# A change to a kernel

A Trainium2 kernel in raw Bass. Each change is traced through the code before it is run; then its result is given, and at the end why.

## The inputs

From the reference program:

~~~python
D_MODEL = 1024
BATCH = 1
SEQ = 256
DEPTH = 2
GRID_W = 64
CTX_LEN = 256
ATTN_HEADS = 4
ATTN_HEAD_DIM = 64
ATTN_V_DIM = 2 * ATTN_HEAD_DIM
ATTN_WIDTH = ATTN_HEADS * ATTN_V_DIM
CONV_WIDTH = D_MODEL // 4
CONV_K = 3
POOL_WIDTH = D_MODEL // 4
POOL_WINDOWS = (2, 4, 8, 16)
POOL_GROUPS = len(POOL_WINDOWS)
POOL_GROUP_DIM = POOL_WIDTH // POOL_GROUPS
MIX_WIDTH = ATTN_WIDTH + CONV_WIDTH + POOL_WIDTH
D_FF = 2816
ROPE_BASE = 10000.0
Q_BLOCK = 128
N_MOD = 9
EPS = 1e-6
COL_SIZES = (ATTN_WIDTH, ATTN_WIDTH, ATTN_WIDTH, CONV_WIDTH, CONV_WIDTH, CONV_WIDTH, POOL_WIDTH)
COL_SPLITS = tuple(int(v) for v in np.cumsum(COL_SIZES)[:-1])
IN_COLS = sum(COL_SIZES)
kernel_name = "hymba_diffattn_conv_pool_macaron_dit"
_drawn_inputs = setup_inputs
def setup_inputs(seed: int = 0) -> dict:
    key = jax.random.key(seed)
    ks = jax.random.split(key, 20)
    def n(k, shape, s):
        return jax.random.normal(k, shape, jnp.float32) * s
    return {
        "x": n(ks[0], (BATCH, SEQ, D_MODEL), 1.0),
        "c": n(ks[1], (BATCH, D_MODEL), 1.0),
        "ctx": n(ks[2], (BATCH, CTX_LEN, D_MODEL), 1.0),
        "c_ctx": n(ks[3], (D_MODEL,), 1.0),
        "norm_w": 1.0 + n(ks[4], (DEPTH, 3, D_MODEL), 0.1),
        "w_mod": n(ks[5], (DEPTH, D_MODEL, N_MOD * D_MODEL), 0.5 * D_MODEL ** -0.5),
        "b_mod": n(ks[6], (DEPTH, N_MOD * D_MODEL), 0.02),
        "ffn1_w_gu": n(ks[7], (DEPTH, D_MODEL, 2 * D_FF), D_MODEL ** -0.5),
        "ffn1_w_down": n(ks[8], (DEPTH, D_FF, D_MODEL), D_FF ** -0.5),
        "ffn2_w_gu": n(ks[9], (DEPTH, D_MODEL, 2 * D_FF), D_MODEL ** -0.5),
        "ffn2_w_down": n(ks[10], (DEPTH, D_FF, D_MODEL), D_FF ** -0.5),
        "w_in": n(ks[11], (DEPTH, D_MODEL, IN_COLS), D_MODEL ** -0.5),
        "w_out": n(ks[12], (DEPTH, MIX_WIDTH, D_MODEL), MIX_WIDTH ** -0.5),
        "q_norm_w": 1.0 + n(ks[13], (DEPTH, ATTN_HEAD_DIM), 0.1),
        "k_norm_w": 1.0 + n(ks[14], (DEPTH, ATTN_HEAD_DIM), 0.1),
        "lambda_qk": n(ks[15], (DEPTH, 4, ATTN_HEAD_DIM), 0.1),
        "subln_w": 1.0 + n(ks[16], (DEPTH, ATTN_V_DIM), 0.1),
        "conv_w": n(ks[17], (DEPTH, CONV_K, CONV_WIDTH), CONV_K ** -0.5),
        "pool_w": n(ks[18], (DEPTH, POOL_GROUPS, POOL_GROUP_DIM, POOL_GROUP_DIM), POOL_GROUP_DIM ** -0.5),
        "pool_scale": 1.0 + n(ks[19], (DEPTH, POOL_WIDTH), 0.1),
    }
def setup_inputs(seed=0):
    import zlib
    import numpy as np
    out = dict(_drawn_inputs(seed))
    spreads = {}
    factors = {'q_norm_w': 5.227, 'k_norm_w': 5.438, 'lambda_qk': 8.0, 'pool_scale': 3.214}
    for name, (base, spread) in spreads.items():
        noise = np.random.default_rng([zlib.crc32(name.encode()), seed]).standard_normal(out[name].shape)
        drawn = base * np.exp(spread * noise) if base else spread * noise
        out[name] = __import__('jax').numpy.asarray(drawn.astype(out[name].dtype))
    for name, factor in factors.items():
        out[name] = (out[name] * factor).astype(out[name].dtype)
    return out
~~~

## The kernel

This version passes the check below. Parts that the changes do not touch are left out, as marked.

~~~python
import math
from contextlib import ExitStack
import numpy as np
import concourse.bass as bass
from concourse import mybir
from concourse.alu_op_type import AluOpType as ALU
F32, F32R = mybir.dt.float32, mybir.dt.float32r
ACT = mybir.ActivationFunctionType
AX = mybir.AxisListType
P = 128
D = 1024
DC = D // P
S = 256
T = 2 * S
DEPTH = 2
F_FF = 2816
FC = F_FF // P
H = 4
DH = 64
N_MOD = 9
EPS = 1e-6
WINDOWS = (2, 4, 8, 16)
GRID_W = 64
PADW = 8
PW = S + 2 * PADW
TILES = 8
BLK = TILES * P
RING = 5
SPL = 4
GU = 2 * FC
DN = FC
HALF = DN // 2
QKB, CB, VB, OB = 8, 8, 4, 8
VQ = QKB
CQ = VQ + VB
OQ = CQ + CB
STEPS = 2 * CB
C_SLOTS = (6, 7, 0, 1, 2, 3, 4, 5)
TAIL_CHUNKS = (6, 7, 4, 5, 0, 1, 2, 3)
FFN = GU + DN
MIX = VB + QKB + CB + OB
PER_LAYER = 2 * FFN + MIX
NB = DEPTH * PER_LAYER
HN = D // 2
PAIRS = DC // 2
KQ = DC // 2
UNITS = DEPTH * N_MOD * 2
UC = HN // P * 2
STATS_WITHIN = ({3: (4, 0), 5: (4, 3), 6: (4, 4)}, {3: (4, 0), 6: (1, 3), 7: (4, 5)})
STATS_BEHIND = ({3: (1,), 4: (2,), 5: (), 6: (5,), 7: (6,)}, {3: (1,), 4: (2,), 5: (), 6: (4,), 7: (6,)})
NORM_FROM, WIDE_FROM = 3, 18
START_UNITS = 4
X_PARTS = 4
WARM = 9
# ... lines 55 to 73 stand in the diff
HALVES_DN = 5
DN_BANKS = ((0, 1, 2, 3), (4, 6, 7, 5))
FIRST = 3
FIRST_BANKS = ((0, 1, 2), (0, 1, 2), (5, 6, 7), (0, 1, 2), (0, 1, 2), (0, 1, 2))
STAT_BANK = (4, 3, 4, 3, 3, 4)
OUT_BANKS = ((4, 5, 6, 7), (0, 1, 2, 3))
TAIL = 4
XW = S + 2
COLS = {}
_at = 0
for _name, _n in (("c", DC * 2), ("norm_w", DEPTH * 3 * DC * 2), ("b_mod", DEPTH * N_MOD * DC * 2),
                  ("eps", 1), ("sel", 2), ("ones", P),
                  ("qw", DEPTH), ("kw", DEPTH), ("subln", DEPTH), ("conv", DEPTH * 2 * 3),
                  ("pscale", DEPTH * 2),
                  ("cos", S), ("sin", S), ("rcnt", 2 * S), ("halves", P),
                  ("ident", P), ("poolw", DEPTH * 2 * P)):
    COLS[_name] = (_at, _n)
    _at += _n
NCOL = _at
EARLY = COLS["qw"][0]
NLAM = DEPTH * 4 * DH
def program(nc, wstream, wmod, cols, x_t, out):
    with ExitStack() as ctx:
        def sb(name, shape, dt=F32):
            return ctx.enter_context(nc.sbuf_tensor(name, shape, dt))
        def sem(name):
            return ctx.enter_context(nc.semaphore(name))
        cb = sb("cb", [P, 2, D])
        ring = ExitStack()
        raw = ring.enter_context(nc.sbuf_tensor("raw", [P, RING, BLK], F32))
        ring.close()
        wlo = sb("wlo", [P, RING, TILES, P], F32R)
        whi = sb("whi", [P, SPL, TILES, P], F32R)
        h = sb("h", [P, DC, T])
        xh = sb("xh", [P, DC, T], F32R)
        xl = sb("xl", [P, DC, T], F32R)
        xh32 = xh[:, :, :].bitcast(F32)
        wm = sb("wm", [P, 2, 2, HN])
        K = sb("K", [P, NCOL])
        cs = sb("cs", [P, DC * 2])
        modc = sb("modc", [P, DEPTH * N_MOD, DC, 2])
        acol = sb("acol", [P, DEPTH * 3, DC, 2])
        gcol = sb("gcol", [P, DEPTH * 3, DC, 2])
        lamc = sb("lamc", [P, DEPTH, 8])
        qws = sb("qws", [P, 16])
        sb("align", [P, P + 64])
        heads = ExitStack()
        qh = heads.enter_context(nc.sbuf_tensor("qh", [P, 3, T], F32R))
        kh = heads.enter_context(nc.sbuf_tensor("kh", [P, 4, T], F32R))
        heads.close()
        shared_a = sb("shared_a", [P, 3 * T])
        products = shared_a[:, 0:D]
        sq = shared_a[:, 0:2 * T].rearrange("p (a t) -> p a t", a=2)
        ssq = shared_a[:, 2 * T:3 * T]
        shared_b = sb("shared_b", [P, 4 * T])
        sil = shared_b[:, 0:2 * T].rearrange("p (a t) -> p a t", a=2)
        af = shared_b[:, 2 * T:4 * T].rearrange("p (a t) -> p a t", a=2)
        lnv = shared_b[:, 0:T]
# ... lines 132 to 237 left out
        mod_col = sem("mod_col")
# ... lines 239 to 385 left out
        def sums_at(f, j):
            return int(j in SECOND[f])
# ... lines 388 to 395 left out
        def unit_steps(u):
            return 2 * PAIRS * (u - START_UNITS)
# ... lines 398 to 401 left out
        def _(sp):
            sp.dma_start(K[:, 0:EARLY], cols[:, 0:EARLY]).then_inc(cols_in, 16)
            xs, k = x_t.rearrange("(c p) t -> p c t", p=P), DC // X_PARTS
            for i in range(X_PARTS):
                sp.dma_start(h[:, k * i:k * (i + 1), :], xs[:, k * i:k * (i + 1), :]).then_inc(x_in[i], 16)
            def load(n):
                sp.dma_start(raw[:, n % RING, :], wstream[n]).then_inc(raw_in[n % RING], 16)
            def start_piece(d):
                sp.dma_start(wm0[:, d, :, :], wmod[2 * d:2 * d + 2].rearrange("r p n -> p r n")).then_inc(wm0_in[d], 16)
            load(0)
            start_piece(0)
            start_piece(1)
            load(1)
            start_piece(2)
            start_piece(3)
            load(2)
            for d in range(4, DC):
                start_piece(d)
            load(3)
            sp.dma_start(K[:, EARLY:NCOL], cols[:, EARLY:NCOL]).then_inc(cols2_in, 16)
            sp.dma_start(lamk[:, :], cols[:, NCOL:NCOL + NLAM]).then_inc(lam_in, 16)
            load(4)
            sp.dma_start(cb[:, :, :].rearrange("p v k -> p (v k)"), cols[:, NCOL + NLAM:NCOL + NLAM + 2 * D])\
                .then_inc(cb_in, 16)
            for n in range(RING, NB):
                sp.wait_ge(block_done, n - RING + 1)
                load(n)
            for d in range(DC):
                sp.wait_ge(h_done, h_count(5, d, 0))
                sp.dma_start(out[d * P:(d + 1) * P, :], h[:, d, 0:S]).then_inc(out_sem, 16)
            sp.wait_ge(out_sem, 16 * DC)
        @block.gpsimd
        def _(pool):
            u0 = START_UNITS * PAIRS
            pool.wait_ge(wm0_in[DC - 1], 16)
            for c in range(2):
                pool.dma_start(wm[:, c, :, :].rearrange("p a n -> p (a n)"), wmod[u0 + c]).then_inc(wm_in[c], 16)
            def loads(a, b):
                with pool.Fori(a, b) as i:
                    for c in range(2):
                        pool.wait_ge(wm_used, i * 2 + (c - 1 - u0))
                        pool.dma_start(wm[:, c, :, :].rearrange("p a n -> p (a n)"),
                                       wmod[bass.ds(i * 2 + c, 1)].rearrange("a p n -> p (a n)"))\
                            .then_inc(wm_in[c], 16)
            def zeros(l):
                pool.wait_ge(evac, EV[l] + 1)
                pool.memset(cu[:, :, :, :], 0.0)
                pool.memset(pad0[:, :, :], 0.0)
                pool.memset(pad1[:, :, :], 0.0).then_inc(pads_zero, 1)
                pool.wait_ge(pooled_done, 2 * l + 1)
                pool.memset(pad0[:, :, :], 0.0)
                pool.memset(pad1[:, :, :], 0.0).then_inc(pads_zero, 1)
            def conv_pool_low(l):
                w = ntile(l)
                for k, c in enumerate(TAIL_CHUNKS[:4]):
                    if l == 1 and k == 0:
                        continue
                    pool.wait_ge(ch_done, 4 * l + k + 1)
                    pool.tensor_tensor(xl[:, c, 0:w], cx[:, c, 0:w], xh32[:, c, 0:w], ALU.subtract)\
                        .then_inc(cl_done, 1)
            after_mix = (LATE_UNIT + 1) * PAIRS // 2 + 1
# ... lines 463 to 471 stand in the diff
            def split(n):
                act.wait_ge(raw_in[n % RING], 16 * (n // RING + 1))
                if n >= SPL:
                    act.wait_ge(block_done, n - SPL + 1)
                act.activation(whi[:, n % SPL, :, :].rearrange("p a b -> p (a b)"), raw[:, n % RING, :], ACT.Copy)\
                    .then_inc(hi_done, 1)
            def split_next(n):
                if n + SPL < NB:
                    split(n + SPL)
            def silu(f, j, n0, w):
                act.wait_ge(block_done, n0 + 2 * j + 2)
                if FC * f + j >= 2:
                    act.wait_ge(mul_done, FC * f + j - 1)
                act.activation(sil[:, j % 2, 0:w], ps[:, gu_bank(f, 2 * j), 0:w], ACT.Silu).then_inc(silu_done, 1)
            def hidden_high(f, j):
                act.wait_ge(mul_done, FC * f + j + 1)
                if f < 3:
                    act.wait_ge(product3, sevens_until(f))
                    act.activation(ah[:, j * T:(j + 1) * T], hid[:, j * T:(j + 1) * T], ACT.Copy).then_inc(ah_done, 1)
                    return
                act.activation(hidden_last[:, j, 0, :], af[:, j % 2, 0:S], ACT.Copy).then_inc(ah_done, 1)
            def x_sums_high():
                for k in range(4):
                    act.wait_ge(tsum_done, 4 * x_sums[0] + k + 1)
                    act.activation(thi[:, k, :, :, :], t32[:, k, :, :, :], ACT.Copy).then_inc(thi_done, 1)
                x_sums[0] += 1
            def weight_sums_high(f, j, n):
                k = seventh(f, j)
                split(n)
                act.wait_ge(wsum_done, 4 * k + 2)
                split(n + 1)
                act.wait_ge(wsum_done, 4 * k + 4)
                a = sums_at(f, j)
                act.activation(shis[a][:, :, :, :].rearrange("p k c n -> p (k c n)"),
                               s32s[a][:, :, :].rearrange("p k n -> p (k n)"), ACT.Copy).then_inc(shi_done, 1)
            def first_copy(f, j):
                k = seventh(f, j)
                if k >= 2:
                    act.wait_ge(two_done, k - 1)
                act.wait_ge(product1, k + 1)
                act.activation(firsts[:, k % 2, :], ps[:, seven_banks(f, j)[2], S:T], ACT.Copy).then_inc(s1_done, 1)
            def silu_seven(f, j):
                k = seventh(f, j)
                act.wait_ge(mul_done, FC * f + j - 1)
                halves = sil[:, j % 2, :].rearrange("p (s h t) -> p s h t", s=2, h=2)
                act.wait_ge(gate_a, k + 1)
                act.activation(halves[:, :, 0, :], ups[:, 0:S].rearrange("p (s t) -> p s t", s=2), ACT.Silu)\
                    .then_inc(silu_a, 1)
                act.wait_ge(gate_b, k + 1)
                act.activation(halves[:, :, 1, :], two_ups[:, S:T].rearrange("p (s t) -> p s t", s=2), ACT.Silu)\
                    .then_inc(silu_done, 1)
            def ffn(l, st):
                f = 2 * l + (st == 2)
                n0 = PER_LAYER * l + (0 if st == 0 else FFN + MIX)
                m = 3 * l + st
                w = width(m)
                for j in range(FC):
                    n = n0 + 2 * j
# ... lines 530 to 533 left out
                    if f == 0 and j == 1:
                        act.wait_ge(cb_in, 16)
                        act.activation(cb[:, :, :], cb[:, :, :], ACT.Silu).then_inc(cb_done, 1)
# ... lines 537 to 647 left out
            def mixer(l):
# ... lines 649 to 732 left out
                        act.wait_ge(qk_used, 8 * (l + 1))
                    act.activation(rq[:, g % 2, :], lnk[:, :], ACT.Exp, scale=-0.5).then_inc(orstd, 1)
                def chunk_high(k):
                    c = TAIL_CHUNKS[k]
                    act.wait_ge(y_done, 4 * l + k + 1)
                    act.activation(xh[:, c, 0:w], cx[:, c, 0:w], ACT.Copy).then_inc(ch_done, 1)
                def tile_high(t):
                    act.wait_ge(os_done, TB[l] + t + 1)
                    act.activation(xh[:, 0:H, t * P:(t + 1) * P], of[:, t, :, :], ACT.Copy).then_inc(yh_done, 1)
                split_next(n0 + VQ)
                if l == 0:
                    head_high(QKB - 2)
                lnexp(QKB - 1)
                split_next(n0 + VQ + 1)
                if l == 0:
                    head_high(QKB - 1)
                unit_exp(0)
                split_next(n0 + VQ + 2)
                unit_exp(1)
                act.wait_ge(block_done, n0 + CQ)
                for t in sorted(range(4), key=value_copied):
                    act.activation(vt[:, t, :], ps[:, 4 + t, :], ACT.Copy).then_inc(evac, 1)
                split_next(n0 + VQ + 3)
                unit_exp(2)
                for p in range(1, STEPS):
                    if p % 2 == 0:
                        conv_out(p // 2 - 1)
                    if p - 1 < len(us) and not (l == 1 and p == len(us) - 2):
                        unit_copy(p - 1)
                    if p == STEPS - 1:
                        act.wait_ge(x_free, l + 1)
                        chunk_high(0)
                        chunk_high(1)
                    for t, e in enumerate(ENDS[l]):
                        if l == 1 and p == e + 2:
                            tile_copy(t)
                            tile_square(t)
                        if l == 0 and p == e + 3:
                            tile_square(t)
                        if p == e + 4:
                            tile_rstd(t, p)
                    if p % 2 == 0:
                        split_next(n0 + CQ + p // 2 - 1)
                    if l == 1 and p == len(us) - 3:
                        unit_copy(p)
                    if p + 2 < len(us):
                        unit_exp(p + 2)
                chunk_high(2)
                conv_out(CB - 1)
                tile_high(0)
                tile_high(1)
                split_next(n0 + OQ - 1)
                chunk_high(3)
                for t in range(2, NT[l]):
                    tile_high(t)
                m = 3 * l + 2
                if l == 0:
                    for d in range(JOINT):
                        split_next(n0 + OQ + d)
                        square(m, d)
                    boundary(m, n0 + OQ + OB)
                else:
                    act.wait_ge(mod_col, UNITS)
                    act.activation(xh_last[:, :, S:XW], modc[:, N_MOD + 6, :, :], ACT.Copy).then_inc(shift_hi, 1)
                    for d in range(DC):
                        split_next(n0 + OQ + d)
                        high_last(d)
                        square(m, d)
                    act.wait_ge(stat_done, stat_count(m, 0))
                    act.activation(lnv[:, 0:S], ps[:, STAT_BANK[m], 0:S], ACT.Ln, bias=col("eps"), scale=1.0 / D)\
                        .then_inc(ln_done, 1)
                    act.wait_ge(ln_done, 2 * m + 1)
                    act.activation(rstd_last, lnv[:, 0:S], ACT.Exp, scale=-0.5).then_inc(rstd_done, 1)
            act.wait_ge(cols_in, 16)
            act.activation(cs[:, :], col("c", 0, DC * 2), ACT.Silu).then_inc(cs_done, 1)
            ln_exp_tables()
            for d in range(DC):
                square(0, d)
            def start_rows(d):
                act.wait_ge(rows_done, d + 1)
                if d >= 2:
                    act.wait_ge(start_turned, d - 1)
                act.activation(wm0_rows[:, d % 2, :], ps[:, ROWS_BANKS[d % 2], 0:EARLY_MODS * P], ACT.Copy)\
                    .then_inc(rows_out, 1)
            def start_high(d):
                high(0, 0, d)
                high(0, 1, d)
            split(0)
            act.wait_ge(stat_done, stat_count(0, 0))
            act.activation(lnv[:, :], ps[:, STAT_BANK[0], :], ACT.Ln, bias=col("eps"), scale=1.0 / D)\
                .then_inc(ln_done, 2)
            act.wait_ge(ln_done, 2)
            act.activation(rstd[:, :], lnv[:, :], ACT.Exp, scale=-0.5).then_inc(rstd_done, 2)
            start_rows(0)
            start_high(0)
            start_rows(1)
            start_high(1)
            split(1)
            start_rows(2)
            start_high(2)
            start_rows(3)
            split(2)
            start_high(3)
            start_rows(4)
            for d in range(4, DC):
                if d + 1 < DC:
                    start_rows(d + 1)
                start_high(d)
                if d == DC - 2:
                    split(3)
            for l in range(DEPTH):
                ffn(l, 0)
                mixer(l)
                if l == 0:
                    ffn(l, 2)
            ffn_last()
        @block.vector
        def _(dve):
            dve.memset(modc[:, X_ONLY // 2:, :, 1], 0.0)
            steps = [0]
            def own(ins):
                steps[0] += 1
                ins.then_inc(dve_step, 1)
                dve.wait_ge(dve_step, steps[0])
            def split(n):
                dve.wait_ge(hi_done, n + 1)
                dve.tensor_tensor(wlo[:, n % RING, :, :].rearrange("p a b -> p (a b)"), raw[:, n % RING, :],
                                  whi[:, n % SPL, :, :].rearrange("p a b -> p (a b)").bitcast(F32), ALU.subtract)\
                    .then_inc(lo_done, 1)
            def split_next(n):
                if n + SPL < NB:
                    split(n + SPL)
            def mod_pair(u, p, junk=products):
                n = unit_steps(u) + 2 * p
                if n == 0:
                    dve.wait_ge(cb_done, 1)
                dve.wait_ge(wm_in[p % 2], 16 * (((u - START_UNITS) * PAIRS + p) // 2 + 1))
                flat = modc[:, :, :, :].rearrange("p a b c -> p (a b c)")
# ... lines 871 to 877 stand in the diff
                dve.sem_inc(wm_used, 1)
            def mod_columns(u0, n):
                flat = modc[:, :, :, :].rearrange("p a b c -> p (a b c)")[:, u0 * UC:(u0 + n) * UC]
                dve.tensor_tensor(flat, flat, col("b_mod", u0 * UC, n * UC), ALU.add).then_inc(mod_col, n)
            def hidden(f, j, w):
                dve.wait_ge(silu_done, FC * f + j + 1)
                dve.tensor_tensor(hid[:, j * T:j * T + w], sil[:, j % 2, 0:w], ps[:, gu_bank(f, 2 * j + 1), 0:w],
                                  ALU.mult).then_inc(mul_done, 1)
            def hidden_low(f, j):
                dve.wait_ge(ah_done, FC * f + j + 1)
                if f < 3:
                    dst = slice(j * T, (j + 1) * T)
                    dve.tensor_tensor(al[:, dst], hid[:, dst], ah[:, dst].bitcast(F32), ALU.subtract).then_inc(al_done, 1)
                    return
                dve.tensor_tensor(hidden_last[:, j, 1, :], af[:, j % 2, 0:S], hidden_last[:, j, 0, :].bitcast(F32),
                                  ALU.subtract).then_inc(al_done, 1)
            def x_whole():
                for c in range(0, DC, 2):
                    dve.tensor_tensor(x32[:, c:c + 2, :, :, :].rearrange("p c s h t -> p (c s h t)"),
                                      xh32[:, c:c + 2, :].rearrange("p c t -> p (c t)"),
                                      xl[:, c:c + 2, :].bitcast(F32).rearrange("p c t -> p (c t)"), ALU.add)\
                        .then_inc(x_sum, 1)
            def x_sums(g):
                def quarter(c, h):
                    return x32[:, c:c + KQ, :, h, :].rearrange("p c s t -> p (c s) t")
                def token_sum(i):
                    return t32[:, i, :, :, :].rearrange("p c s t -> p (c s) t")
                b11, b12, b21, b22 = quarter(0, 0), quarter(0, 1), quarter(KQ, 0), quarter(KQ, 1)
                dve.wait_ge(x_sum, 4 * g + 4)
                dve.tensor_tensor(token_sum(0), b11, b12, ALU.subtract).then_inc(tsum_done, 1)
                dve.tensor_tensor(token_sum(1), b22, b12, ALU.subtract).then_inc(tsum_done, 1)
                dve.wait_ge(tsum_done, 4 * g + 1)
                dve.scalar_tensor_tensor(token_sum(2), token_sum(0), -1.0, b22, ALU.mult, ALU.subtract)\
                    .then_inc(tsum_done, 1)
                dve.wait_ge(tsum_done, 4 * g + 3)
                dve.scalar_tensor_tensor(token_sum(3), token_sum(2), -1.0, b21, ALU.mult, ALU.subtract)\
                    .then_inc(tsum_done, 1)
            def x_sums_low(g):
                for k in range(4):
                    dve.wait_ge(thi_done, 4 * g + k + 1)
                    dve.tensor_tensor(tlo[:, k, :, :, :], t32[:, k, :, :, :], thi[:, k, :, :, :].bitcast(F32),
                                      ALU.subtract).then_inc(tlo_done, 1)
            def weight_sums(f, j, n):
                k = seventh(f, j)
                gate, up = raw[:, n % RING, :], raw[:, (n + 1) % RING, :]
                dve.wait_ge(raw_in[n % RING], 16 * (n // RING + 1))
                dve.wait_ge(raw_in[(n + 1) % RING], 16 * ((n + 1) // RING + 1))
                if sums_used(f, j):
                    dve.wait_ge(product3, sums_used(f, j))
                h, s32 = KQ * P, s32s[sums_at(f, j)]
                dve.tensor_tensor(s32[:, 0, :], up[:, 0:h], up[:, h:2 * h], ALU.add).then_inc(wsum_done, 1)
                dve.tensor_tensor(up[:, 0:h], up[:, 0:h], gate[:, 0:h], ALU.add).then_inc(wsum_done, 1)
                dve.wait_ge(wsum_done, 4 * k + 1)
                dve.tensor_tensor(s32[:, 1, :], s32[:, 0, :], gate[:, 0:h], ALU.add).then_inc(wsum_done, 1)
                dve.wait_ge(wsum_done, 4 * k + 3)
                dve.tensor_tensor(s32[:, 2, :], s32[:, 1, :], gate[:, h:2 * h], ALU.add).then_inc(wsum_done, 1)
            def weight_sums_low(f, j):
                dve.wait_ge(shi_done, seventh(f, j) + 1)
# ... lines 936 to 968 left out
            def seven_mul(f, j):
# ... lines 970 to 972 left out
                dve.scalar_tensor_tensor(hid[:, j * T:(j + 1) * T], ups, -1.0, sil[:, j % 2, :], ALU.mult, ALU.mult)                    .then_inc(mul_done, 1)
            def gate_columns(m):
                l, st = divmod(m, 3)
                dve.wait_ge(mod_col, 2 * (N_MOD * l + 3 * st + 3))
                own(dve.tensor_scalar(gcol[:, m, :, :], modc[:, N_MOD * l + 3 * st + 2, :, :],
                                      1.0 if st == 1 else 0.5, None, ALU.mult))
            def update(m, d, bank, s=None):
                for v in range(streams(m + 1)) if s is None else (s,):
                    ins = dve.scalar_tensor_tensor(h[:, d, v * S:(v + 1) * S], ps[:, bank, v * S:(v + 1) * S],
                                                   gcol[:, m, d, v:v + 1], h[:, d, v * S:(v + 1) * S],
                                                   ALU.mult, ALU.add)
                ins.then_inc(h_done, 1)
            def update_wide(m, d, bank):
                own(dve.scalar_tensor_tensor(h[:, d, 0:S], ps[:, bank, S:2 * S], gcol[:, m, d, 0:1], h[:, d, 0:S],
                                             ALU.mult, ALU.add))
                dve.scalar_tensor_tensor(h[:, d, 0:S], ps[:, bank, 0:S], gcol[:, m, d, 0:1], h[:, d, 0:S],
                                         ALU.mult, ALU.add).then_inc(h_done, 1)
# ... lines 990 to 1000 left out
            def scale_columns(m):
                l, st = divmod(m, 3)
                dve.wait_ge(mod_col, 2 * (N_MOD * l + 3 * st + 2))
                own(dve.scalar_tensor_tensor(
                    acol[:, m, :, :].rearrange("p a b -> p (a b)"),
                    modc[:, N_MOD * l + 3 * st + 1, :, :].rearrange("p a b -> p (a b)"), 1.0,
                    col("norm_w", m * DC * 2, DC * 2), ALU.add, ALU.mult))
            def scaled(m, s, d):
# ... lines 1009 to 1013 left out
                dve.scalar_tensor_tensor(xt[:, (g - 1) % 4, :], h[:, d, s * S:(s + 1) * S],
                                         acol[:, m, d, s:s + 1], rstd[:, s * S:(s + 1) * S],
                                         ALU.mult, ALU.mult).then_inc(xt_done, 1)
# ... lines 1017 to 1067 left out
            def ffn(l, st):
# ... lines 1069 to 1072 left out
                u0, nu = UNIT_AT[f]
                made = [0]
                def mods(count, junk=products):
                    for _ in range(count):
                        mod_pair(u0 + made[0] // PAIRS, made[0] % PAIRS, junk)
# ... lines 1078 to 1093 left out
                    if j == 3:
                        x_sums_low(f)
                    for c in HALVES_AT[f].get(j, ()):
                        hidden_low(f, c)
                    mods(MODS_GU[f].get(j, 0))
                    if f == 0 and j == 1:
                        dve.wait_ge(lam_in, 16)
                        lambda_sums()
                    if seven(f, j):
                        seven_begin(f, j)
                        seven_end(f, j)
                        if seven(f, j + 2):
                            weight_sums(f, j + 2, n + 4)
                        seven_mul(f, j)
                    else:
                        hidden(f, j, w)
                    if seven(f, j + 1) and not seven(f, j + 2):
                        split_next(n)
                    if not seven(f, j + 2):
                        split_next(n + 1)
                nd = n0 + GU
                for b in range(HALF):
                    if b < HALF - 1:
                        split_next(nd + b)
                    for c in range(HALVES_DN + 2 * b, min(HALVES_DN + 2 * b + 2, FC)):
                        hidden_low(f, c)
                    mods(MODS_DN[f].get(b, 0), shared_b[:, 2 * T:4 * T])
                early = made[0] // PAIRS
                mod_columns(u0, early)
                gate_columns(m)
                scale_columns(m + 1)
                split_next(nd + HALF - 1)
                dve.wait_ge(block_done, nd + HALF)
                for d in range(JOINT):
                    update(m, d, DN_BANKS[0][d])
                    if d:
                        add_square(m + 1, d - 1)
                add_square(m + 1, JOINT - 1)
                nd += HALF
                for b in range(HALF - TAIL):
                    split_next(nd + b)
                    mods(MODS_DN[f].get(HALF + b, 0), shared_b[:, 2 * T:4 * T])
                    if f == 0 and b == 2:
                        dve.wait_ge(cols2_in, 16)
                        lambda_ends()
                assert made[0] == nu * PAIRS
                if early < nu:
                    mod_columns(u0 + early, nu - early)
                dve.wait_ge(block_done, nd + HALF - TAIL)
                for d in range(JOINT, DC):
                    update(m, d, DN_BANKS[1][d % 4])
                boundary(m + 1, nd + HALF, DN_BANKS)
            def low_last(d):
                dve.wait_ge(ha_hi, d + 1)
                dve.scalar_tensor_tensor(xl_last[:, d, 0:S], h[:, d, 0:S], acol[:, 5, d, 0:1],
                                         xh_last[:, d, 0:S].bitcast(F32), ALU.mult, ALU.subtract).then_inc(ha_lo, 1)
            def ffn_last():
                f, m, w = 3, 5, S
# ... lines 1152 to 1158 stand in the diff
                        hidden_low(f, j - 1)
                    b = 2 * j % 4
                    if j == 0:
                        dve.wait_ge(rstd_done, 2 * m + 1)
                    for d in normed_at(j):
                        dve.scalar_tensor_tensor(normed(d), h[:, d, 0:S], acol[:, m, d, 0:1], rstd_last,
                                                 ALU.mult, ALU.mult).then_inc(xn_done, 1)
                    dve.wait_ge(srow_done, j + 1)
                    if 2 * j < WIDE_FROM:
                        dve.tensor_tensor(gu_last, ps[:, b:b + 2, 0:S], rows, ALU.mult).then_inc(gu_scaled, 1)
                    else:
                        dve.tensor_tensor(gu_last, ps[:, b:b + 2, 0:S], low_products(j), ALU.add).then_inc(gu_scaled, 1)
                    split_next(n0 + 2 * j + 1)
                    for d in normed_at(j):
                        dve.wait_ge(xn_hi, d + 1)
                        dve.scalar_tensor_tensor(xh[:, d, S:T], normed(d), modc[:, N_MOD + 6, d, 0:1],
                                                 xh[:, d, 0:S].bitcast(F32), ALU.add, ALU.subtract).then_inc(xn_lo, 1)
                    dve.wait_ge(gu_scaled, j + 1)
                    dve.wait_ge(silu_done, F0 + j + 1)
                    if 2 * j < WIDE_FROM:
                        dve.scalar_tensor_tensor(af[:, j % 2, 0:w], gu_last[:, 1, :], srow[:, j % 2, 1, 0:1],
                                                 sil[:, j % 2, 0:w], ALU.add, ALU.mult).then_inc(mul_done, 1)
                    else:
                        dve.tensor_tensor(af[:, j % 2, 0:w], gu_last[:, 1, :], sil[:, j % 2, 0:w], ALU.mult)\
# ... lines 1183 to 1190 stand in the diff
                nd += HALF
                for b in range(HALF - TAIL):
                    split_next(nd + b)
                for d in range(JOINT, DC):
                    if d < DC - 1:
                        dve.wait_ge(part_done, PART0[m] + d - JOINT + 1)
                    else:
                        dve.wait_ge(block_done, nd + HALF)
                    if d < WIDE_ENDS:
                        update_wide(m, d, DN_BANKS[0][d % 4])
                    else:
                        update(m, d, DN_BANKS[0][d % 4])
            def conv_sum(l, c):
                ns = ntile(l) // S
                sv = lambda j: cx[:, j, 0:ns * S].rearrange("p (s t) -> p s t", t=S)
                cw = COLS["conv"][0] + (2 * l + c) * 3
                u, y = cu[:, c, 0:ns, :], sv(c)
                dve.wait_ge(evac, EV[l] + CQ + 5 + c)
                dve.wait_ge(pads_zero, 2 * l + 1)
                own(dve.tensor_tensor(u[:, :, 1:S + 1], sv(c), sv(2 + c), ALU.mult))
                own(dve.tensor_scalar(y, u[:, :, 1:S + 1], K[:, cw + 1:cw + 2], None, ALU.mult))
                own(dve.scalar_tensor_tensor(y, u[:, :, 0:S], K[:, cw:cw + 1], y, ALU.mult, ALU.add))
                own(dve.scalar_tensor_tensor(y, u[:, :, 2:S + 2], K[:, cw + 2:cw + 3], y, ALU.mult, ALU.add))
            def conv_gate(l, c):
                w = ntile(l)
                dve.wait_ge(evac, EV[l] + CQ + 7 + c)
                dve.tensor_tensor(cx[:, 4 + c, 0:w], cx[:, c, 0:w], cx[:, 4 + c, 0:w], ALU.mult).then_inc(y_done, 1)
            def pool_begin(l, c):
                ns = ntile(l) // S
                dve.wait_ge(evac, EV[l] + CQ + 1 + c)
                dve.wait_ge(pads_zero, 2 * l + c + 1)
                own(dve.tensor_copy(pad0[:, 0:ns, PADW:PADW + S],
                                    cx[:, 6 + c, 0:ns * S].rearrange("p (s t) -> p s t", t=S)))
            def pool_window(l, c, k):
                ns = ntile(l) // S
                src, dst = (pad0, pad1) if k % 2 == 0 else (pad1, pad0)
                win = WINDOWS[k]
                a, b = (1, 0) if k == 0 else (win // 4, -(win // 4))
                lo, hi = win // 2, PW - win // 2 + 1
                own(dve.tensor_tensor(dst[:, 0:ns, lo:hi], src[:, 0:ns, lo - a:hi - a],
                                      src[:, 0:ns, lo - b:hi - b], ALU.add))
                if k >= 2 * c:
                    g = k - 2 * c
                    pr = slice(64 * g, 64 * g + 64)
                    own(dve.tensor_tensor(cy[pr, 0:ns, :], dst[pr, 0:ns, PADW:PADW + S], rc(c, ns)[pr], ALU.mult))
            def pool_end(l, c):
                ns = ntile(l) // S
                u = cx[:, 6 + c, 0:ns * S].rearrange("p (s t) -> p s t", t=S)
                dve.tensor_tensor(u, cy[:, 0:ns, :], u, ALU.subtract).then_inc(pooled_done, 1)
            def pool_scale(l, c, p):
                w = ntile(l)
                dve.wait_ge(pool_mm, 2 * l + c + 1)
                dve.tensor_scalar(cx[:, 6 + c, 0:w], ps[:, idle_bank(p), 0:w], col("pscale", 2 * l + c), None, ALU.mult)\
                    .then_inc(y_done, 1)
            def rc(c, ns):
                a = COLS["rcnt"][0] + c * S
                return K[:, a:a + S].rearrange("p (o t) -> p o t", o=1).broadcast_to([P, ns, S])
            def rope(l, b):
                qk = 8 * l + b
                wb = T if b < 4 else ntile(l)
                dve.wait_ge(rq_done, qk + 1)
                dve.scalar_tensor_tensor(kq[:, b, 0:wb], kq[:, b, 0:wb], col("kw", l) if b < 4 else qws[:, l:l + 1],
                                         rq[:, b % 2, 0:wb], ALU.mult, ALU.mult).then_inc(qk_used, 1)
                dve.wait_ge(qk_used, qk + 1)
                own(dve.stream_shuffle(shf[:, :], kq[:, b, 0:S], [(p + 16) % 32 for p in range(32)]))
                dve.tensor_tensor(kq[:, b, 0:S], kq[:, b, 0:S], col("cos", 0, S), ALU.mult)
                own(dve.tensor_tensor(rot[:, :], shf[:, :], col("sin", 0, S), ALU.mult))
# ... lines 1258 to 1267 left out
            def lambda_sums():
                for l in range(DEPTH):
                    for b in range(2):
                        a = l * 4 * DH + 2 * b * DH
                        own(dve.tensor_tensor(lamt[:, b, :], lamk[:, a:a + DH], lamk[:, a + DH:a + 2 * DH], ALU.mult))
                        own(dve.tensor_reduce(lamc[:, l, b:b + 1], lamt[:, b, :], AX.X, ALU.add))
                dve.sem_inc(lam_red, 1)
            def lambda_ends():
                own(dve.tensor_scalar(qws[:, 0:DEPTH], col("qw", 0, DEPTH), DH ** -0.5, None, ALU.mult))
                dve.wait_ge(lam_exp, 1)
                for l in range(DEPTH):
                    own(dve.tensor_tensor(lamc[:, l, 4:5], lamc[:, l, 3:4], lamc[:, l, 2:3], ALU.subtract))
                    own(dve.tensor_scalar(lamc[:, l, 5:6], lamc[:, l, 4:5], lam_init[l], None, ALU.subtract))
                    own(dve.tensor_scalar(lamc[:, l, 6:7], col("subln", l), 1.0 - lam_init[l], None, ALU.mult))
            def mixer(l):
# ... lines 1283 to 1302 left out
                def unit_dif(k):
# ... lines 1304 to 1309 left out
                    dve.tensor_scalar(nlin[:, u % 2, 0:n], linv[:, u % 2, 1, 0:n], lamc[:, l, 5:6], None, ALU.mult)
                    if u >= 3:
                        dve.wait_ge(tr_done, u - 2)
                    for j in range(n):
                        keys = slice(j * wk, (j + 1) * wk)
                        ins = dve.tensor_scalar(att[:, u % 3, keys], prob[:, u % 2, 0, keys],
                                                linv[:, u % 2, 0, j:j + 1], None, ALU.mult)
                    own(ins)
                    for j in range(n):
                        keys = slice(j * wk, (j + 1) * wk)
                        ins = dve.scalar_tensor_tensor(att[:, u % 3, keys], prob[:, u % 2, 1, keys],
                                                       nlin[:, u % 2, j:j + 1], att[:, u % 3, keys],
                                                       ALU.mult, ALU.add)
# ... lines 1323 to 1333 left out
                def tile_scale(t):
# ... lines 1335 to 1337 left out
                    dve.scalar_tensor_tensor(flat(of[:, t, :, :]), flat(of[:, t, :, :]), lamc[:, l, 6:7],
                                             rq[:, g % 2, :], ALU.mult, ALU.mult).then_inc(os_done, 1)
# ... lines 1340 to 1407 left out
                gate_columns(m)
# ... lines 1409 to 1438 left out
            def start_columns(d):
# ... lines 1440 to 1445 left out
                own(dve.scalar_tensor_tensor(acol[:, 0, d, :], modc[:, 1, d, :], 1.0, col("norm_w", 2 * d, 2),
                                             ALU.add, ALU.mult))
# ... lines 1448 to 1462 left out
            dve.sem_inc(mod_col, START_UNITS)
# ... lines 1464 to 1471 left out
        def _(pe):
# ... lines 1473 to 1725 left out
            def mixer(l):
# ... lines 1727 to 1767 left out
                def scores(k):
# ... lines 1769 to 1776 left out
                    if l == 1:
                        pe.wait_ge(qk_ready, 8 * l + H + hds[-1] + 1)
                        for b in range(2):
                            rows = slice(DH * b, DH * b + DH)
                            ins = pe.matmul(ps[:, 2 * (u % 2) + b, :], kq[rows, H + hds[0], t * P:(t + 1) * P],
                                            kq[rows, hds[0], :], start=True, stop=True)
# ... lines 1783 to 1785 left out
                    for j, hd in enumerate(hds):
                        q_hi, k_hi = kq_high(H + hd), kq_high(hd)
                        q_lo, k_lo = kql[:, H + hd, :], kql[:, hd, :]
                        for i, (q, k_) in enumerate(((q_hi, k_hi), (q_hi, k_lo), (q_lo, k_hi))):
                            for b in range(2):
                                rows = slice(DH * b, DH * b + DH)
                                ins = pe.matmul(ps[:, 2 * (u % 2) + b, j * wk:(j + 1) * wk],
                                                q[rows, t * P:(t + 1) * P], k_[rows, T - wk:T],
# ... lines 1794 to 1934 left out
def kernel(x, c, ctx, c_ctx, norm_w, w_mod, b_mod, ffn1_w_gu, ffn1_w_down, ffn2_w_gu, ffn2_w_down,
# ... lines 1936 to 1940 left out
    for l in range(DEPTH):
# ... lines 1942 to 1947 left out
        q, k, v, cb, cc, cxx, pu = (wi[:, a:b] for a, b in
# ... lines 1949 to 1952 left out
        stream += [blocks_of(a, DC, 1) for a in (pu, cc, cxx, cb)]
# ... lines 1954 to 1957 left out
    wmod = np.ascontiguousarray(f(w_mod).reshape(DEPTH, D, 2 * N_MOD, PAIRS, P).transpose(0, 2, 3, 4, 1)
                                .reshape(UNITS * PAIRS, P, D))
# ... lines 1960 to 2008 left out
~~~

## The check

Each version is built for the chip and then run in the instruction-level simulator with its race detector on. The run must end, and the outputs must be finite and agree with the reference within bounds. A version can fail by a data race, a semaphore race, a deadlock, NaN or inf, wrong values, a read of memory that it has not written, or a refusal by the build. The simulator fills memory that was never written with NaN and refuses most reads of bytes that still belong to an earlier tile.

## Change 1, to the kernel above

~~~diff
--- before.py
+++ after.py
@@ -55,19 +55,19 @@
 SPARE_BANK = 2
 EARLY_MODS = 2
 ROWS_BANKS, TURN_BANKS = (5, 7), (6, 3)
-UNIT_AT = {0: (4, 12), 1: (16, 9), 2: (25, 11)}
+UNIT_AT = {0: (4, 12), 1: (16, 9), 2: (25, 9), 3: (34, 2)}
 LATE_UNIT = 15
 X_ONLY = 28
 SEVENS = ((7, 9, 11, 14, 17, 19),
-          (4, 5, 7, 8, 10, 11, 13, 14, 16, 18, 20),
-          (4, 5, 7, 8, 10, 11, 13, 14, 16, 18, 20))
+          (4, 6, 7, 9, 10, 12, 13, 15, 16, 18, 20),
+          (4, 6, 7, 9, 10, 12, 13, 15, 16, 18, 20))
 MODS_GU = ({2: 1, 3: 1, 4: 2, 5: 2, 6: 2, 8: 2, 9: 1, 10: 2, 11: 1, 12: 2, 13: 2, 14: 1, 15: 2, 16: 2, 18: 2, 19: 2, 20: 2},
-           {1: 1, 2: 1, 6: 2, 9: 2, 12: 2, 14: 1, 15: 2, 16: 1, 17: 2, 19: 2, 20: 2},
-           {1: 1, 2: 1, 6: 2, 9: 2, 11: 2, 12: 2, 13: 2, 14: 2, 15: 2, 16: 2, 17: 2, 18: 2, 19: 2, 20: 2})
+           {1: 1, 2: 1, 3: 1, 5: 2, 8: 2, 11: 2, 14: 2, 16: 1, 17: 2, 18: 1, 19: 2, 20: 1},
+           {1: 1, 2: 1, 3: 1, 5: 2, 8: 2, 11: 2, 14: 2, 16: 1, 17: 2, 18: 1, 19: 2, 20: 1})
 MODS_DN = ({0: 1, 1: 1, 2: 1, 3: 1, 4: 1, 5: 1, 6: 1, 7: 1, 8: 1, 9: 1, 10: 1, 11: 1, 12: 2, 13: 1, 14: 1, 15: 1, 16: 1, 17: 1},
            {0: 1, 1: 1, 2: 1, 3: 1, 4: 1, 5: 1, 6: 1, 7: 1, 8: 1, 9: 1, 10: 1, 11: 1, 12: 1, 13: 1, 14: 1, 15: 1, 16: 1, 17: 1},
            {0: 1, 1: 1, 2: 1, 3: 1, 4: 1, 5: 1, 6: 1, 7: 1, 8: 1, 9: 1, 10: 1, 11: 1, 12: 1, 13: 1, 14: 1, 15: 1, 16: 1, 17: 1})
-SECOND = ((), (5, 8, 11, 14), (5, 8, 11, 14))
+SECOND = ((), (7, 10, 13, 15), (7, 10, 13, 15))
 HALVES_AT = ({20: (0, 1), 21: (2, 3, 4)},
              {21: (0, 1, 2, 3, 4)},
              {21: (0, 1, 2, 3, 4)})
@@ -463,9 +463,11 @@
             loads(u0 // 2 + 1, after_mix)
             zeros(0)
             conv_pool_low(0)
-            loads(after_mix, UNITS * PAIRS // 2)
+            after_gu = UNIT_AT[3][0] * PAIRS // 2 + 1
+            loads(after_mix, after_gu)
             zeros(1)
             conv_pool_low(1)
+            loads(after_gu, UNITS * PAIRS // 2)
         @block.scalar
         def _(act):
             x_sums = [0]
@@ -871,7 +873,7 @@
                 for v in range(2 if u < X_ONLY else 1):
                     at = u * UC + 2 * p + v
                     rows = wm[:, p % 2, :, :].rearrange("p a n -> p (a n)")
-                    dve.scalar_tensor_tensor(rows if v else junk, rows, 1.0, cb[:, v, :], ALU.mult, ALU.mult,
+                    dve.scalar_tensor_tensor(junk if u < X_ONLY and v == 0 else rows, rows, 1.0, cb[:, v, :], ALU.mult, ALU.mult,
                                              accum_out=flat[:, at:at + 1])\
                         .then_inc(mod_acc, 1 if u < X_ONLY else 2)
                 dve.wait_ge(mod_acc, n + 2)
@@ -1152,7 +1154,6 @@
                 F0 = FC * f
                 n0 = PER_LAYER + FFN + MIX
                 rows = rstd_last.rearrange("p (o t) -> p o t", o=1).broadcast_to([P, 2, S])
-                gate_columns(m)
                 for j in range(FC):
                     split_next(n0 + 2 * j)
                     if j:
@@ -1183,8 +1184,13 @@
                             .then_inc(mul_done, 1)
                 hidden_low(f, FC - 1)
                 nd = n0 + GU
+                u0, nu = UNIT_AT[f]
                 for b in range(HALF):
                     split_next(nd + b)
+                    if b < nu * PAIRS:
+                        mod_pair(u0 + b // PAIRS, b % PAIRS)
+                mod_columns(u0, nu)
+                gate_columns(m)
                 dve.wait_ge(block_done, nd + HALF)
                 for d in range(JOINT):
                     update_wide(m, d, DN_BANKS[1][d])
~~~

### Trace

1. The diff, hunk by hunk.
 - `UNIT_AT`: f=2 goes from (25, 11) to (25, 9); a new entry gives f=3 (34, 2).
 - `SEVENS`, `MODS_GU`, `SECOND`: f=1 and f=2 get new step lists. These pick the steps that use the `s32s`/`shis` buffers and the steps that run `mod_pair`.
 - Pool queue: `loads(after_mix, 72)` is cut at `after_gu`; the rest runs after `conv_pool_low(1)`. Touches `wm`, `wm_in`, `wm_used`.
 - `mod_pair`: the discarded product goes to `junk` only for u < 28 with v = 0, otherwise in place to `rows` (`wm`).
 - `ffn_last`, start: `gate_columns(m)` removed.
 - `ffn_last`, down phase: `mod_pair` for units 34 and 35, then `mod_columns(34, 2)`, then `gate_columns(5)`. Touches `modc`, `gcol`, `mod_acc`, `wm_used`, `mod_col`.

2. Unit totals. `UNITS` = 2·9·2 = 36 and `PAIRS` = 8/2 = 4. New coverage: start 4, f=0 units 4..15, f=1 units 16..24, f=2 units 25..33, f=3 units 34..35. The total is 4+12+9+9+2 = 36, so none is missed or repeated.

3. Pairs in f=1 and f=2. New `MODS_GU`: 1+1+1+2+2+2+2+1+2+1+2+1 = 18. `MODS_DN` is 18 ones. The sum 36 equals 9·4, which satisfies `assert made[0] == nu * PAIRS` in both.

4. Pool loads. `after_mix` = 16·4/2+1 = 33 and `after_gu` = 34·4/2+1 = 69, so the loops are 33..68 and 69..71. Trip i=68, c=0 loads pair 136 and waits `wm_used` ≥ 136−1−16 = 119, meaning pairs 16..134 are used. After f=2 the vector queue has used (34−4)·4 = 120, so trip 68 clears, c=1 waiting for 120 as well. Trip 69, c=0 waits for 121, which comes only from unit 34 in `ffn_last`. Placed after `zeros(1)` and `conv_pool_low(1)`, that wait cannot hold up the mixer's Pool work. This ordering closes.

5. `mod_pair` in place. Units 34 and 35 are ≥ `X_ONLY` = 28, so one trip v=0 runs with output and input both `rows`. The result `accum_out` goes to `flat[:, at]`; the elementwise output is not needed. Does the next load overwrite `wm` too early? `dve.wait_ge(mod_acc, n + 2)` precedes `dve.sem_inc(wm_used, 1)`, and the increment here is 2. For u=34, p=0, n = 2·4·30 = 240 and the wait is 242, matching 240 from the earlier pairs plus 2. The load follows `wm_used`, so it is ordered. Input and output are the same bytes in the same order, with two SBUF inputs. Such an operation has no two-port mode in the skill's list, so the half-split overlap hazard does not arise.

6. Down phase of `ffn_last`. `HALF` = 22/2 = 11, and `nu * PAIRS` = 8, so b=0..7 run pairs 0..7 of units 34 and 35, while b=8..10 run none. Then `mod_columns(34, 2)` raises `mod_col` by 2. Does `gate_columns(5)` see its columns? It waits `mod_col` ≥ 2·(9+6+3) = 36, reached at that point. `gcol[:, 5]` is first used by `update_wide` after it. Within the vector queue alone the move is consistent.

7. Who else waits on `mod_col`? With units 34 and 35 moved, the value stays 4+12+9+9 = 34 from the end of f=2 until step 6's `mod_columns`.
 - Vector: `scale_columns(5)` waits for 2·(9+6+2) = 34. Satisfied.
 - Scalar queue, `mixer(1)`: `act.wait_ge(mod_col, UNITS)` asks for 36. It stands just before `act.activation(xh_last[:, :, S:XW], modc[:, N_MOD + 6, :, :], ACT.Copy)`. That copy needs only modulation 15, that is units 30 and 31, but the wait names 36. The diff has no hunk on that line.

8. Can 36 be reached while the scalar queue stands there? The increments shown are `sem_inc(mod_col, START_UNITS)` for 4 and `mod_columns` with n. The last 2 come only from `ffn_last` on the vector queue, after its whole gate/up loop and the first down half. Does that part need the scalar engine past the wait? At j=0 the code has `dve.wait_ge(rstd_done, 2 * m + 1)`, with m=5, so 11. The scalar code that follows the blocked wait issues `act.activation(rstd_last, ...).then_inc(rstd_done, 1)`, which supplies the eleventh: five earlier statistics at 2 each give 10, as the indexing 2·m+1 implies.

9. Could the vector queue pass by another route? `low_last` also waits `ha_hi` ≥ d+1, whose producer is evidently `high_last(d)`, issued on the scalar queue after the same wait. Further, `silu_done` and `xn_hi` in the `ffn_last` loop come from the scalar engine's `ffn_last`, later in its queue still. The Trainium skill's architecture overview gives each engine its own instruction stream with one program counter, meeting others only through semaphores; a blocked wait therefore blocks everything behind it. Scalar waits for `mod_col` = 36; vector waits for `rstd_done` = 11 (or `ha_hi` first). The cycle is closed and does not depend on timing.

10. The remaining place: `SEVENS` and `SECOND`. Sevens 6/7, 9/10, 12/13 have the later step in buffer 1, but for 15/16 it is 15 that is in `SECOND`. Steps 13 and 15 share buffer 1. The write is held by `dve.wait_ge(product3, sums_used(f, j))`; `sums_used` and the storage of `s32s` are left out. At j=13 the sums for 15 are written, and at j=14 two `mod_pair`s use `products`, or write in place if u ≥ 28. Whether those bytes coincide cannot be settled from the printed lines, nor can the low half's place. It stays open as a possible race, not an established one.

11. Weighing. Unit totals, Pool loads, the `mod_acc` counts and the moved `gate_columns` hold. The scalar wait for 36 was met after f=2 in the former arrangement, and is now behind work that depends on the scalar engine itself. That stall is certain on every schedule, whereas the buffer-1 question is only possible. The forecast is that the kernel stops in layer 1 at the end of the mixer, scalar and vector engines waiting on each other.

Verdict before the run: it deadlocks (chance of passing: 3 in 100).

### Result

The version deadlocked.

~~~text
DeadlockException: Deadlock detected!
simulate(): machine quiescent with 11 timeline(s) still parked — deadlock:
  Core 0: DVE waits for ACT, ACT waits for DVE.
  The program has branches, so an instruction said to be still to come may never run.
  Core 0: DVE is stuck at I-6975 (TensorTensor, kernel.py:1427): shift_hi (Sem192) is 0 and must be >= 1. ACT I-3073 (Activation, kernel.py:798) would add 1, but ACT is stuck at it.
  Core 0: ACT is stuck at I-3073 (Activation, kernel.py:798): mod_col (Sem134) is 34 and must be >= 36. DVE I-7369 (TensorTensor, kernel.py:883) would add 2, but comes 225 instructions after I-6975, where DVE is stuck.
  Core 0: PL is stuck at I-17898 (FusedRegOps, just before kernel.py:443): wm_used (Sem130) is 120 and must be >= 121. DVE I-7320 (EventSemaphore, just before kernel.py:861) would add 1, but comes 193 instructions after I-6975, where DVE is stuck; 7 more instructions would add to it.
  Core 0: SP is stuck at I-574 (DMACopy, kernel.py:408): block_done (Sem112) is 250 and must be >= 25
~~~

## Trying a fix

Steps 7 and 8 found it: ACT needs `mod_col` 36 but has 34, and DVE's last 2 come 225 instructions after it parks on `shift_hi`, earlier than step 8's `rstd_done`. The copy needs units 30 and 31; `UNIT_AT[3][0]`, 34, covers them. SP's line is cut.

~~~diff
--- before.py
+++ after.py
@@ -795,5 +795,5 @@
                     boundary(m, n0 + OQ + OB)
                 else:
-                    act.wait_ge(mod_col, UNITS)
+                    act.wait_ge(mod_col, UNIT_AT[3][0])
                     act.activation(xh_last[:, :, S:XW], modc[:, N_MOD + 6, :, :], ACT.Copy).then_inc(shift_hi, 1)
                     for d in range(DC):
~~~

The scalar wait is met by the 34 already reached, so `shift_hi` rises and the vector queue moves on to units 34 and 35. Their increment of `mod_col` follows `shift_hi`, hence the wait, so it should not race. One risk was hidden so far: left-out storage may reuse `wm` or `cb` during `ffn_last`. Passing is likelier than not. Chance of passing: 77 in 100.

The patched version passed the check.

The run confirms the cure, though not on a chip: the wait now asks for the count that f=2 completes, and no part of the change is given up. Waiting for 34 is slightly more than the copy's units 30 and 31 need, yet both amounts are added before `mixer(1)`. The forecast's risk, a guess at left-out lines, did not show. The printed lines show no other place to mend. The change's hunks were not tested singly.

## Why change 1 failed

The rule is that a wait may count only increments that can happen without what the waiting engine signals behind it. It comes from the Trainium skill's architecture overview: engines run their own instruction streams and meet through semaphores. Its page on debugging hangs lists unsatisfiable semaphore waits as a cause.

The line was protected before the change by `UNIT_AT` giving f=2 `(25, 11)`: 4+12+9+11 = 36 was complete before `mixer(1)`. A chip would hang likewise; it was not run there.

The trace in hindsight. Steps 7 and 8 decided it. Step 9 names the wrong partner: "vector waits for `rstd_done` = 11 (or `ha_hi` first)". The vector queue stops earlier, on `shift_hi`, at a line left out. Step 7 quotes the wait in front of that signal's activation without asking who consumes it, and step 9 guessed the producer of `ha_hi`. Step 4's arithmetic agrees with the message. The doubt left open in step 10 is settled for the simulator: the patched version keeps those lists, and the race detector found nothing.

To carry over. When the last increments of a counting semaphore move later in the program, check each wait that counts them, and follow what the waiting engine signals behind it to see whether the moved work depends, directly or through another engine, on any of those signals.
